# A change to a kernel

A Trainium2 kernel in raw Bass. Each change is traced through the code before it is run; then its result is given, and at the end why.

## The inputs

From the reference program:

~~~python
D_MODEL = 1024
BATCH = 1
SEQ = 256
DEPTH = 2
HEAD_DIM = 64
N_HEADS_A = 4
N_HEADS_B = 4
N_HEADS_C = 4
N_HEADS_D = 4
N_KV_D = 2
DIFF_DIM = HEAD_DIM // 2
IDX_HEADS = 8
IDX_DIM = 64
TOPK_MAX = 256
WINDOW = 128
BLOCK = 128
D_FF = 4 * D_MODEL
D_PLE = 256
ROPE_THETA = 10000.0
EPS = 1e-6
NEG_INF = -1e30
MIX_WIDTH = (N_HEADS_A + N_HEADS_B + N_HEADS_C + N_HEADS_D) * HEAD_DIM
SPLIT_WIDTHS = (
    N_HEADS_A * HEAD_DIM, N_HEADS_A * HEAD_DIM, N_HEADS_A * HEAD_DIM,
    IDX_HEADS * IDX_DIM, IDX_DIM, IDX_HEADS,
    N_HEADS_B * HEAD_DIM, N_HEADS_B * HEAD_DIM, N_HEADS_B * HEAD_DIM,
    N_HEADS_B,
    N_HEADS_C * HEAD_DIM, N_HEADS_C * HEAD_DIM, N_HEADS_C * HEAD_DIM,
    N_HEADS_D * HEAD_DIM, N_KV_D * HEAD_DIM, N_KV_D * HEAD_DIM,
)
D_IN = sum(SPLIT_WIDTHS)
ATTN_GROUPS = ((128, 1), (512, 4), (2048, 16))
N_GROUPS = len(ATTN_GROUPS)
HEADS_PER_GROUP = 6
N_ATTN_HEADS = N_GROUPS * HEADS_PER_GROUP
ATTN_WIDTH = N_ATTN_HEADS * HEAD_DIM
def setup_inputs(seed=0):
    out = dict(first_inputs(seed))
    for name, value in second_inputs(seed + 1).items():
        if name != "x":
            out[name + "_2"] = value
    return out
def setup_inputs(seed=0):
    import zlib
    import numpy as np
    out = dict(_drawn_inputs(seed))
    spreads = {}
    factors = {'lambda_q2': 5.467,
     'diff_subln': 2.851,
     'norm_pre_mlp': 2.765,
     'norm_post_mlp': 2.983,
     'rel_bias_2': 8.0,
     'b_in_2': 8.0,
     'sinks': 4.735}
    for name, (base, spread) in spreads.items():
        noise = np.random.default_rng([zlib.crc32(name.encode()), seed]).standard_normal(out[name].shape)
        drawn = base * np.exp(spread * noise) if base else spread * noise
        out[name] = __import__('jax').numpy.asarray(drawn.astype(out[name].dtype))
    for name, factor in factors.items():
        out[name] = (out[name] * factor).astype(out[name].dtype)
    return out
~~~

## The kernel

This version passes the check below. Parts that the changes do not touch are left out, as marked.

~~~python
import math
from contextlib import ExitStack
import numpy as np
import concourse.bass as bass
from concourse import mybir
F32 = mybir.dt.float32
F32R = mybir.dt.float32r
BF16 = mybir.dt.bfloat16
I32 = mybir.dt.int32
ALU = mybir.AluOpType
ACT = mybir.ActivationFunctionType
AX = mybir.AxisListType
P = 128
DM = 1024
S = 256
TILES = S // P
DEPTH = 2
KB = DM // P
# ... lines 19 to 23 left out
HD = 64
# ... lines 25 to 31 left out
B_Q, B_K, B_V, B_F = 1352, 1608, 1864, 2120
C_Q, C_K, C_V = 2124, 2380, 2636
D_Q, D_K, D_V = 2892, 3148, 3276
D_IN = 3404
# ... lines 36 to 42 left out
HG = 6
GROUPS = ((128, 1), (512, 4), (2048, 16))
# ... lines 45 to 54 left out
T_QK, T_JOB, T_MIX, T_N2, T_P, T_MLP, T_PX, TS1 = 4, 11, 30, 34, 38, 40, 56, 60
# ... lines 56 to 62 left out
SCALE = {"A": HD ** -0.5, "B": HD ** -0.5, "C": (HD // 2) ** -0.5, "D": HD ** -0.5, "E": HD ** -0.5}
# ... lines 64 to 76 left out
class Tally:
    def __init__(self, sem, per, credit=0, step=1):
        self.sem, self.per, self.credit, self.step = sem, per, credit, step
    def at(self, blk, layer, k):
        base = self.credit + (DEPTH * self.per[0] if blk else 0)
        return layer * (self.per[blk] * self.step) + (k + base) * self.step
def constants():
    i = np.arange(P)
    c = {}
    ident = np.eye(P, dtype=np.float32)
# ... lines 87 to 110 left out
    onehot = (np.arange(32)[:, None] == bucket[None]).astype(np.float32) * np.float32(HD ** 0.5)
    ok = np.concatenate([np.tile((dist >= 0) & (d <= w) & (d % s == 0), (HG, 1)) for w, s in GROUPS])
# ... lines 113 to 117 left out
def program(nc, a, out):
    bias_rows = nc.dram_tensor("bias_rows", (18, P, 512), F32, kind="Internal").ap()
    with ExitStack() as ctx:
        def sb(name, shape, dt=F32):
            return ctx.enter_context(nc.sbuf_tensor(name, shape, dt))
        def psum(name, shape):
            return ctx.enter_context(nc.psum_tensor(name, shape, F32))
        def sem(name):
            return ctx.enter_context(nc.semaphore(name))
# ... lines 127 to 129 left out
        X = sb("X", [P, TILES, DM])
# ... lines 131 to 137 left out
        arena = sb("arena", [P, 17100])
        def room(lo, *dims):
            n = int(np.prod(dims))
            ap = arena[:, lo:lo + n]
            if len(dims) == 1:
                return ap
            names = "abcd"[:len(dims)]
            kw = {names[i]: dims[i] for i in range(1, len(dims))}
            return ap.rearrange(f"p ({' '.join(names)}) -> p {' '.join(names)}", **kw)
        Z = room(0, TILES, D_IN)
# ... lines 148 to 183 left out
        ident = sb("ident", [P, P])
        identb = sb("identb", [P, P], BF16)
        maskb = sb("maskb", [P, 2, P], BF16)
        amask = sb("amask", [P, TILES, S], BF16)
        decay = sb("decay", [P, RH, 2, P])
        rowsb = decay[0:18].rearrange("p a b c -> p (a b c)")[:, 0:512]
        rowsb_of = lambda g: decay[HG * g:HG * g + HG].rearrange("p a b c -> p (a b c)")[:, 0:512]
        rot = sb("rot", [P, 2, TILES, P])
        cosd = sb("cosd", [P, TILES, 96])
        sind = sb("sind", [P, TILES, 96])
        freq = sb("freq", [P, 96])
        posi = sb("posi", [P, TILES], I32)
        posf = sb("posf", [P, TILES])
        small = sb("small", [P, 424])
# ... lines 198 to 206 stand in the diff
        IW = sb("IW", [P, TILES, IDX_HEADS])
        SCO = sb("SCO", [P, S])
        m8 = sb("m8", [P, 8])
        LF = sb("LF", [P, 5, TILES, 4])
        bns = sb("bns", [P, 4, 6])
        bna = sb("bna", [P, 4, 2])
        G = psum("G", [P, 4, 512])
        T = psum("T", [P, 2, 512])
        A = psum("A", [P, 2, 512])
        s_raw = [Tally(sem(f"s_raw{n}"), (UNITS1 // RAW, UNITS2 // RAW + more), step=16)
                 for n, more in enumerate((1, 1, FJ - 1, FJ - 1))]
# ... lines 218 to 221 left out
        s_evac = Tally(sem("s_evac"), (CH1, 29), credit=2)
# ... lines 223 to 225 left out
        s_x = Tally(sem("s_x"), (3, 2), credit=1)
        s_xh = Tally(sem("s_xh"), (3, 2), credit=1)
        s_ng = Tally(sem("s_ng"), (8, 0))
        s_sq = Tally(sem("s_sq"), (8, 0))
        s_ss = Tally(sem("s_ss"), (2, 0))
# ... lines 231 to 237 stand in the diff
        s_lg = Tally(sem("s_lg"), (2, 0))
        s_dot = Tally(sem("s_dot"), (3, 0))
# ... lines 240 to 252 left out
        s_pp = Tally(sem("s_pp"), (2, 0), credit=2)
# ... lines 254 to 261 left out
        s_yr = Tally(sem("s_yr"), (0, RH))
        s_sz = Tally(sem("s_sz"), (0, 8))
# ... lines 264 to 270 stand in the diff
        s_rot0 = sem("s_rot0")
        s_tab = sem("s_tab")
        s_ang = sem("s_ang")
        s_sin = sem("s_sin")
        s_bmm = sem("s_bmm")
        s_bvec = sem("s_bvec")
        s_brow = sem("s_brow")
        s_dec = sem("s_dec")
        s_seen = sem("s_seen")
        s_tile = sem("s_tile")
# ... lines 281 to 287 stand in the diff
                sp.wait_ge(s_lo.sem, s_lo.at(blk, L, u - RAW + 1))
                dst = raw[:, slot, 0:kb * cols].rearrange("p (k n) -> p k n", n=cols)
                return sp.dma_start(dst, src).then_inc(s_raw[slot].sem, 16)
# ... lines 291 to 308 stand in the diff
                    for c in range(2):
                        for k in range(2):
# ... lines 311 to 319 left out
                for n, name in enumerate(("norm_post_mix", "norm_post_mlp")):
                    sp.dma_start(gains[:, n:n + 1, :], a[name][bass.ds(L, 1), :].partition_broadcast(P)).then_inc(
                        s_gain.sem, 16)
                sp.dma_start(PB[:], a["p"][bass.ds(L, 1)].rearrange("l b (m p) d -> p (l b m) d", p=P)).then_inc(
# ... lines 324 to 342 left out
            sp.wait_ge(s_mix.sem, s_mix.at(0, DEPTH, 0))
            with sp.Fori(0, DEPTH) as L:
# ... lines 345 to 368 left out
                for n, name in enumerate(("ln1_g_2", "ln1_b_2")):
                    sp.dma_start(gains[:, n:n + 1, :], a[name][bass.ds(L, 1), :].partition_broadcast(P)).then_inc(
# ... lines 371 to 399 left out
                sp.wait_ge(s_x.sem, s_x.at(1, L, 1))
                for n, name in enumerate(("ln2_g_2", "ln2_b_2")):
                    sp.dma_start(gains[:, n:n + 1, :], a[name][bass.ds(L, 1), :].partition_broadcast(P)).then_inc(
                        s_gain.sem, 16)
            for m, done in enumerate((s_xh, s_x)):
                sp.wait_ge(done.sem, done.at(1, DEPTH, 0))
                sp.dma_start(out.rearrange("b (m p) d -> p (b m) d", p=P)[:, m], X[:, m]).then_inc(s_out, 16)
# ... lines 407 to 451 left out
        def _(pe):
# ... lines 453 to 507 left out
            def turn_ahead(blk, L, t, n):
                pe.wait_ge(s_xh.sem, s_xh.at(blk, L, n))
                row_turn(blk, L, t, 0)
            def first_chunk(blk, L, c, t, x, group=0):
                for m in range(TILES):
                    for k in range(2):
                        if (m, k) == (0, 1):
                            pe.wait_ge(s_x.sem, s_x.at(blk, L, x))
# ... lines 516 to 554 left out
            def pair_turn(L, q, kt):
                m = JOBS2[q][1]
                pe.wait_ge(s_exp.sem, s_exp.at(1, L, q + 1))
                pe.wait_ge(s_o.sem, s_o.at(1, L, q))
# ... lines 559 to 569 stand in the diff
                rows = slice(m * P, (m + 1) * P)
                if kind == "A":
# ... lines 572 to 575 left out
                if kind == "B":
                    pe.wait_ge(s_const3, 48)
                    pe.wait_ge(s_lf.sem, s_lf.at(0, L, 3))
                pe.wait_ge(s_exp.sem, s_exp.at(0, L, q - 1))
                for u in range(4):
                    if kind == "C":
                        qb, kb = 13 + u // 2, 15 + u // 2
                        part = slice(32 * (2 * x + u % 2), 32 * (2 * x + u % 2) + 32)
                    else:
                        qb, kb = {"A": (5 + u // 2, 7 + u // 2), "B": (9 + u // 2, 11 + u // 2),
                                  "D": (17 + u // 2, 19 + u // 2)}[kind]
                        part = slice(HD * (u % 2), HD * (u % 2) + HD)
# ... lines 588 to 603 left out
            def logits2(L, q):
# ... lines 605 to 607 left out
                for g in range(3):
                    for h in range(2):
                        part = slice(HD * h, HD * (h + 1))
# ... lines 611 to 614 left out
            def run_jobs(blk, L, jobs, t0, logits, probs, beside=None):
                for q in range(len(jobs) + 2):
# ... lines 617 to 622 left out
                    if 1 <= q <= len(jobs):
# ... lines 624 to 630 stand in the diff
                    pe.wait_ge(s_evac.sem, s_evac.at(0, L, c - 1))
                    chunk(0, L, 0, 2 * c, c % 2)
                zb = lambda col: [Z[:, m, col:col + P] for m in range(TILES)]
# ... lines 634 to 637 left out
                def dots(m, heads, n_dot):
                    n = (m + 1) * P
                    for h in heads:
                        part = slice(HD * (h % 2), HD * (h % 2) + HD)
# ... lines 642 to 694 left out
                pe.wait_ge(s_tfree.sem, s_tfree.at(0, L, T_N2))
# ... lines 696 to 716 left out
                pe.wait_ge(s_pp.sem, s_pp.at(0, L, 1))
# ... lines 718 to 721 left out
                pe.wait_ge(s_pp.sem, s_pp.at(0, L, 2))
                last_pair(0, L, [(U_PLE1 + 3 + k, XH, XL, UK * k, UK, bank_pair(0), k == 0, k == 1) for k in range(2)],
                          lambda: turn_ahead(0, L, TS1, 3))
            with pe.Fori(0, DEPTH) as L:
# ... lines 726 to 769 left out
                def outputs(h):
# ... lines 771 to 773 left out
                    nc.tensor.matmul(A[:, 1], SCT[:, h, S:S + P], v(1), start=False, stop=True).then_inc(s_ro.sem, 1)
# ... lines 775 to 846 left out
        def _(act):
            def act_(out_, in_, func, **kw):
                return nc.scalar.activation(out_, in_, func, **kw)
            def hi(blk, L, i, c):
# ... lines 851 to 853 left out
                act_(whi[:, c % PARTS, 0:n], raw[:, slot, 0:n], ACT.Copy).then_inc(s_hi.sem, 1)
# ... lines 855 to 869 left out
            def row_hi(blk, L, t, m, gain=None):
                for b in range(2):
                    tt = t + 2 * m + b
                    act.wait_ge(s_t.sem, s_t.at(blk, L, tt + 1))
                    src = T[:, tt % 2, :].rearrange("p (k s) -> p k s", s=P)
                    dst = XH[:, UK * b:UK * b + UK, m * P:(m + 1) * P]
                    if gain is None:
                        ins = act_(dst, src, ACT.Copy)
                    else:
                        for k in range(UK):
                            ins = act_(dst[:, k, :], src[:, k, :], ACT.Copy, scale=gain[:, UK * b + k:UK * b + k + 1])
                    ins.then_inc(s_thi.sem, 1)
# ... lines 882 to 888 left out
            def root(blk, L, k, norm, n, m=0):
                act.wait_ge(s_ms.sem, s_ms.at(blk, L, k))
                act_(stat[:, 1, norm, m:m + n], stat[:, 0, norm, m:m + n], ACT.Sqrt).then_inc(s_sd.sem, 1)
            def exps(blk, L, q, jobs, probs):
# ... lines 893 to 897 left out
                for u in range(4):
                    ins = act_(probs[:, q % 2, u, 0:n], logit(q, u)[:, 0:n], ACT.Exp, bias=nm[:, q, u:u + 1],
                               scale=SCALE[kind], accum_out=ls[:, q, u:u + 1])
                ins.then_inc(s_exp.sem, 1)
            def pair_exps(L, q):
                m = JOBS2[q][1]
                act.wait_ge(s_nm.sem, s_nm.at(1, L, q + 1))
                for h in range(2):
                    ins = act_(PR2[m][:, h], PR2[m][:, h], ACT.Exp, bias=nm[:, q, h:h + 1], scale=SCALE["E"],
                               accum_out=ls[:, q, h:h + 1])
                ins.then_inc(s_exp.sem, 1)
            def pair_copies(L, q):
                m = JOBS2[q][1]
                for kt in range(m + 1):
                    for h in range(2):
# ... lines 913 to 941 stand in the diff
                    ins = act_(room(12288, TILES, DM)[:, m], X[:, m, :], ACT.Square, accum_out=stat[:, 0, 0, m:m + 1])
                ins.then_inc(s_ss.sem, 1)
                root(0, L, 1, 0, 2)
                def project(i, c, cols=COLS):
                    act.wait_ge(s_used.sem, s_used.at(0, L, 4 * i + 2 * c + 2))
                    for m in range(TILES):
                        dst = Z[:, m, c * COLS:c * COLS + cols] if isinstance(i, int) else \
                            Z[:, m, bass.ds(i * 1024 + c * COLS, cols)]
                        src = pair(2 if c == CH1 - 1 else c % 2)[:, m, 0:cols]
                        ins = act_(dst, src, ACT.Copy, scale=stat[:, 2, 0, m:m + 1])
                    ins.then_inc(s_evac.sem, 1)
                act.wait_ge(s_rs.sem, s_rs.at(0, L, 1))
# ... lines 954 to 959 stand in the diff
                    act.wait_ge(s_rlf.sem, s_rlf.at(0, L, m))
                    dst = RL[:, heads[0]:heads[0] + len(heads), 0:n].rearrange("p (j b) s -> p b j s", b=2)
                    act_(dst, A[:, :, 0:nj * n].rearrange("p b (j s) -> p b j s", s=n), ACT.Relu).then_inc(s_rl.sem, 1)
# ... lines 963 to 972 left out
                act_(LF[:, 1], LF[:, 1], ACT.Exp).then_inc(s_lg.sem, 1)
# ... lines 974 to 976 left out
                act_(LF[:, 2], LF[:, 2], ACT.Ln).then_inc(s_lg.sem, 1)
# ... lines 978 to 993 left out
                turn_hi(0, L, 0, T_MIX + 2, UK, XH[:, UK:KB])
                def square(k, m, n, bank):
                    act_(room(8192, 2, TILES, COLS)[:, n, m], pair(bank)[:, m, :], ACT.Square,
# ... lines 997 to 999 left out
                square(2, 0, 0, 1)
# ... lines 1001 to 1013 stand in the diff
                ins.then_inc(s_ss.sem, 1)
                root(0, L, 5, 3, 2)
                act.wait_ge(s_rs.sem, s_rs.at(0, L, 2))
                def inner(i, j, used, bank=0):
                    act.wait_ge(s_used.sem, s_used.at(0, L, 4 * i + used))
                    for m in range(TILES):
                        ins = act_(H[:, m, :], pair(bank)[:, m, :], ACT.Relu, scale=stat[:, 2, 3, m:m + 1])
# ... lines 1021 to 1037 left out
                act_(PP[:, :, 0:COLS], pair(0), ACT.Copy).then_inc(s_pp.sem, 1)
# ... lines 1039 to 1050 left out
                act_(PP[:, :, COLS:DM], pair(0), ACT.Copy).then_inc(s_pp.sem, 1)
                hi(0, L, 0, U_PLE1 + 2)
                row_hi(0, L, T_PX, 1)
                his(0, L, 0, U_PLE1 + 3, U_PLE1 + 4)
                def sigmoid(n, m):
                    act_(SG[:, m], pair(1 - n)[:, m], ACT.Sigmoid).then_inc(s_sg.sem, 1)
                act.wait_ge(s_sgf.sem, s_sgf.at(0, L, 0))
                act.wait_ge(s_used.sem, s_used.at(0, L, U_PLE1 + 3))
                sigmoid(0, 0)
                sigmoid(0, 1)
# ... lines 1061 to 1070 stand in the diff
                hi(*nxt, 0, 1)
                row_hi(*nxt, 0, 1, gain)
            for L in range(DEPTH):
# ... lines 1074 to 1093 left out
                def gate(c, func, dst, src):
                    act.wait_ge(s_evac.sem, s_evac.at(1, L, c + 1))
                    act_(dst, src, func).then_inc(s_sz.sem, 1)
# ... lines 1097 to 1123 left out
                def inner2(i, j, used, bank=0):
                    act.wait_ge(s_used.sem, s_used.at(1, L, 4 * i + used))
                    act_(H2, pair(bank)[:, :, 0:256], ACT.Silu).then_inc(s_act.sem, 1)
# ... lines 1127 to 1141 left out
                if L + 1 < DEPTH:
                    hi(1, L + 1, 0, 0)
                    row_hi(1, L + 1, 0, 0)
                    hi(1, L + 1, 0, 1)
                root(1, L, 8, 3, 1, 1)
                if L + 1 < DEPTH:
                    row_hi(1, L + 1, 0, 1)
# ... lines 1149 to 1157 stand in the diff
            half = 16
            while half:
                for n in range(2):
                    v = lamv[:, n * 128:n * 128 + 64].rearrange("p (l d) -> p l d", d=32)
                    dst = v[:, :, 0:half] if half > 1 else lsum[:, 2 * n:2 * n + 2].unsqueeze(2)
                    ins = tt(dst, v[:, :, 0:half], v[:, :, half:2 * half], ALU.add)
                if half > 1:
# ... lines 1165 to 1179 stand in the diff
            pool.drain()
# ... lines 1181 to 1197 stand in the diff
                rope(pool, nc.gpsimd, RTP, A_K, 4, HD, 0).then_inc(s_prope.sem, 1)
                pool.drain()
# ... lines 1200 to 1206 left out
                rope(pool, nc.gpsimd, RTP, D_K, 2, HD, 0)
# ... lines 1208 to 1213 left out
            pool.wait_ge(s_bvec, 1)
            for g in range(3):
                pool.dma_start(bias_rows[g::3], rowsb_of(g).unsqueeze(1).to_broadcast([HG, P, 512])).then_inc(s_brow, 16)
            pool.wait_ge(s_brow, 48)
            pool.dma_start(decay[:], a["c_decay"]).then_inc(s_dec, 16)
            for L in range(DEPTH):
                def bias_tiles(j, free):
                    pool.wait_ge(*free)
                    pool.sem_inc(s_tile, 1)
# ... lines 1223 to 1228 left out
        def _(dve):
            tt, ts, stt = nc.vector.tensor_tensor, nc.vector.tensor_scalar, nc.vector.scalar_tensor_tensor
            def lo(blk, L, i, c):
                n, slot = size(blk, c), c % RAW
                dve.wait_ge(s_hi.sem, s_hi.at(blk, L, 4 * i + c + 1))
                tt(wlo[:, c % PARTS, 0:n], raw[:, slot, 0:n], whi[:, c % PARTS, 0:n].bitcast(F32),
                   ALU.subtract).then_inc(s_lo.sem, 1)
            def los(blk, L, i, *cs):
                for c in cs:
                    lo(blk, L, i, c)
# ... lines 1239 to 1258 left out
            def row_lo(blk, L, t, m, b, gain=None):
                tt_ = t + 2 * m + b
                dve.wait_ge(s_thi.sem, s_thi.at(blk, L, split_no(blk, tt_) + 1))
                src = T[:, tt_ % 2, :].rearrange("p (k s) -> p k s", s=P)
                hx, lx = (x[:, UK * b:UK * b + UK, m * P:(m + 1) * P] for x in (XH, XL))
                if gain is None:
                    ins = tt(lx, src, hx.bitcast(F32), ALU.subtract)
                else:
                    for k in range(UK):
                        ins = stt(out=lx[:, k, :], in0=src[:, k, :], scalar=gain[:, UK * b + k:UK * b + k + 1],
                                  in1=hx[:, k, :].bitcast(F32), op0=ALU.mult, op1=ALU.subtract)
                ins.then_inc(s_tfree.sem, 1)
            def row_los(blk, L, t, m, gain=None):
                for b in range(2):
                    row_lo(blk, L, t, m, b, gain)
            def mean(norm, n, width):
                return ts(stat[:, 0, norm, 0:n], stat[:, 0, norm, 0:n], 1.0 / width, EPS, ALU.mult, ALU.add)
            def row_mean(norm, m):
# ... lines 1277 to 1279 left out
                ts(st, st, 1.0 / DM, EPS, ALU.mult, ALU.add).then_inc(s_ms.sem, 1)
# ... lines 1281 to 1283 left out
            def prep(blk, L, q, jobs):
                kind, m, _ = jobs[q]
                n = (m + 1) * P
                dve.wait_ge(s_log.sem, s_log.at(blk, L, q + 1))
                g = G[:, 2 * (q % 2):2 * (q % 2) + 2, :].rearrange("p b (h s) -> p h b s", s=S)
# ... lines 1289 to 1300 stand in the diff
                if m == 0:
                    dve.wait_ge(s_br[j % 2].sem, s_br[j % 2].at(1, L, j // 2 + 1))
                dve.wait_ge(s_log.sem, s_log.at(1, L, q + 1))
                dve.sem_inc(s_seen, 1)
                for h in range(2):
                    bias = BR[j % 2][:, 3 * h:3 * h + 3, P * (1 - m):S].bitcast(F32)
                    nc.vector.tensor_tensor_reduce(PR2[m][:, h], logit_set(q, h), bias, 1.0, 2 * NEG, ALU.add, ALU.max,
                                                   mx[:, q, h:h + 1])
                dve.drain()
                ts(nm[:, q, 0:2], mx[:, q, 0:2], -SCALE["E"], None, ALU.mult).then_inc(s_nm.sem, 1)
            def pair_outputs(L, q):
# ... lines 1312 to 1315 left out
                tt(YA[:, m, 2 * j * HD:2 * (j + 1) * HD].rearrange("p (h d) -> p h d", h=2),
                   heads_out(q).rearrange("p (h d) -> p h d", h=2),
                   rl[:, q, 0:2].unsqueeze(2).to_broadcast([P, 2, HD]), ALU.mult).then_inc(s_o.sem, 1)
            def copy_turned(blk, L, q, jobs, t0, dst):
                kind, m, _ = jobs[q]
                w = 4 * P
                for kt in range(m + 1):
                    t = t0 + job_banks(jobs, q) + kt
                    dve.wait_ge(s_t.sem, s_t.at(blk, L, t + 1))
                    nc.vector.tensor_copy(dst[:, q % 2, kt, 0:w], T[:, t % 2, 0:w]).then_inc(s_tfree.sem, 1)
            def outputs(blk, L, q, jobs):
                kind, m, x = jobs[q]
                dve.wait_ge(s_pv.sem, s_pv.at(blk, L, q + 1))
                if kind == "D":
                    tt(ls[:, q, :], ls[:, q, :], es[:, q, :], ALU.add)
# ... lines 1331 to 1333 left out
                src = A[:, q % 2, 0:4 * HD].rearrange("p (u d) -> p u d", d=HD)
                by = rl[:, q, :].unsqueeze(2).to_broadcast([P, 4, HD])
                if kind != "C":
                    dst = Z[:, m, MIX0 + MIXCOL[kind]:MIX0 + MIXCOL[kind] + 4 * HD].rearrange("p (u d) -> p u d", d=HD)
# ... lines 1338 to 1344 stand in the diff
                dve.drain()
                two = CB.rearrange("p (h m d) -> p h m d", m=2, d=HD)
                tt(CO[:, m, :, :].rearrange("p (h x) d -> p h x d", x=2)[:, :, x, :], two[:, :, 0, :], two[:, :, 1, :], ALU.add).then_inc(s_o.sem, 1)
            def run_jobs(blk, L, jobs, t0, dst, beside=None):
                for q in range(len(jobs) + 2):
# ... lines 1350 to 1354 left out
                        outputs(blk, L, q - 2, jobs)
                    if beside:
# ... lines 1357 to 1392 stand in the diff
                tt(NG[:, m, cols], pair(bank)[:, m, :], gains[:, row, cols], ALU.mult).then_inc(s_ng.sem, 1)
            def add_normed(norm, m):
                dve.drain()
                for c in range(2):
                    xc = X[:, m, c * COLS:(c + 1) * COLS]
# ... lines 1398 to 1411 stand in the diff
                rope(dve, nc.vector, RT, A_IQ, 9, HD, 0)
                ts(IW[:], Z[:, :, A_IW:A_IW + IDX_HEADS], IDX_HEADS ** -0.5 * HD ** -0.5, None, ALU.mult)
                dve.drain()
                for r in range(2):
                    ins = nc.vector.tensor_copy(DUP[:, :, r * HD:(r + 1) * HD], Z[:, :, A_IK:A_IK + HD])
                ins.then_inc(s_rope.sem, 1)
                los(0, L, 0, 8, 9, 10)
# ... lines 1419 to 1437 left out
                def mask(m):
# ... lines 1439 to 1441 left out
                    ts(sc, sc, TAKEN / 2, NEG, ALU.is_gt, ALU.mult)
                    dve.drain()
# ... lines 1444 to 1452 stand in the diff
                        ts(LF[:, 3], LF[:, 0], 0.0, None, ALU.min)
                        return
                    dve.wait_ge(s_lg.sem, s_lg.at(0, L, step))
                    if step == 1:
                        ts(LF[:, 2], LF[:, 1], 1.0, None, ALU.add).then_inc(s_lf.sem, 1)
                        return
                    tt(LF[:, 3], LF[:, 3], LF[:, 2], ALU.subtract)
                    dve.drain()
                    ts(LF[:, 4], LF[:, 3], -1.0 / SCALE["B"], None, ALU.mult).then_inc(s_lf.sem, 1)
# ... lines 1462 to 1472 left out
                def beside(q):
                    if q == 0:
                        lo(0, L, 0, 13)
                    elif q == 3:
                        dve.wait_ge(s_evac.sem, s_evac.at(0, L, CH1))
                        rope(dve, nc.vector, RT, D_Q, 4, HD, 0).then_inc(s_rope.sem, 1)
# ... lines 1479 to 1489 left out
                nc.vector.tensor_reduce(stat[:, 0, 1, :], CS.rearrange("p m h d -> p (m h) d"), AX.X, ALU.add)
                dve.drain()
                mean(1, 8, HD).then_inc(s_ms.sem, 1)
# ... lines 1493 to 1495 left out
                tt(co, co, stat[:, 2, 1, :].unsqueeze(2).to_broadcast([P, 8, HD]), ALU.mult)
                dve.drain()
# ... lines 1498 to 1504 stand in the diff
                lo(0, L, 0, U_OUT + 3)
# ... lines 1506 to 1508 left out
                row_mean(2, 0)
# ... lines 1510 to 1525 stand in the diff
                dve.drain()
                def inner(i, j, bank=0):
                    dve.wait_ge(s_act.sem, s_act.at(0, L, i + j + 1))
                    for m in range(TILES):
                        ins = stt(out=H[:, m, :], in0=pair(bank)[:, m, :], scalar=stat[:, 2, 3, m:m + 1], in1=H[:, m, :],
# ... lines 1531 to 1561 left out
                row_los(0, L, T_PX, 1)
                los(0, L, 0, U_PLE1 + 3, U_PLE1 + 4)
                def gated_add(n, m):
# ... lines 1565 to 1570 left out
                    return tt(X[:, m, cols], X[:, m, cols], TMP[:, m], ALU.add)
# ... lines 1572 to 1578 stand in the diff
                row_lo(*nxt, 0, 0, 1, gain)
                gated_add(1, 1).then_inc(s_x.sem, 1)
                lo(*nxt, 0, 1)
                row_los(*nxt, 0, 1, gain)
            for L in range(DEPTH):
                def project(i, c, dst, cols=COLS):
# ... lines 1585 to 1587 left out
                    tt(dst, pair(bank)[:, :, 0:cols], BIN[:, c % 2, 0:cols].unsqueeze(1).to_broadcast([P, TILES, cols]),
                       ALU.add).then_inc(s_evac.sem, 1)
# ... lines 1590 to 1598 left out
                tt(ZV[:, :, 0:256], pair(0)[:, :, 256:512], half[:, :, 256:512], ALU.add).then_inc(s_evac.sem, 1)
# ... lines 1600 to 1633 left out
                def decayed(h):
                    dve.wait_ge(s_sc.sem, s_sc.at(1, L, h + 1))
                    tt(SCT[:, h, 0:S], A[:, h % 2, 0:S], decay[:, h].rearrange("p a b -> p (a b)"), ALU.mult)
                    tt(SCT[:, h, S:S + P], A[:, h % 2, S:S + P], decay[:, h, 0], ALU.mult).then_inc(s_sd2.sem, 1)
# ... lines 1638 to 1646 left out
                def normalise(h):
# ... lines 1648 to 1655 left out
                    ts(stat[:, 0, h % 2, 0:2], b[:, :, 1], LN_EPS, None, ALU.add).then_inc(s_ms.sem, 1)
# ... lines 1657 to 1690 left out
                for n in range(2):
# ... lines 1692 to 1695 left out
                    tt(mc, mc, TMP2, ALU.add).then_inc(s_m.sem, 1)
# ... lines 1697 to 1709 left out
                def row_spread(norm, m):
# ... lines 1711 to 1713 left out
                    ts(stat[:, 0, norm, m:m + 1], bna[:, m, 1:2], LN_EPS, None, ALU.add).then_inc(s_ms.sem, 1)
                def row_norm(k, norm, m):
# ... lines 1716 to 1724 left out
                    ins.then_inc((s_xh, s_x)[m].sem, 1)
# ... lines 1726 to 1789 left out
~~~

## The check

Each version is built for the chip and then run in the instruction-level simulator with its race detector on. The run must end, and the outputs must be finite and agree with the reference within bounds. A version can fail by a data race, a semaphore race, a deadlock, NaN or inf, wrong values, a read of memory that it has not written, or a refusal by the build. The simulator fills memory that was never written with NaN and refuses most reads of bytes that still belong to an earlier tile. The race detector takes semaphore waits and drains, with what follows from them, as order. Queue order serves between TensorE's matmuls and transposes, except in the row-tile case below; on another engine it does not order a compute instruction's write after an earlier compute instruction's read, whatever the distance. It also counts as data races, when nothing orders them, two engines on one PSUM bank and 32-partition quadrant, reads included; two matmuls from different row tiles of one tiling mode into one bank and quadrant; and two Pool instructions in which different Q7 cores both read or both write the same 16 partitions, the cores being counted from each operand's start partition. A wait on an engine's compute instruction covers its earlier compute instructions. Most reads of SBUF or PSUM bytes last written under another tensor's name are refused, padding included.

## Change 1, to the kernel above

~~~diff
--- before.py
+++ after.py
@@ -198,9 +198,8 @@
         bforget, sink = small[:, 0:8], small[:, 8:16]
         subln, lamv, lamc = small[:, 16:144], small[:, 144:400], small[:, 400:404]
         lsum, lam = small[:, 404:408], small[:, 408:410]
-        cur = sb("cur", [P, 90])
+        sink8 = sb("sink8", [P, 8])
         pre = sb("pre", [P, 2, DEPTH, KB])
-        prec = sb("prec", [P, 2, KB])
         stat = sb("stat", [P, 3, 5, 8])
         mx, nm, ls = (sb(n, [P, 12, 4]) for n in ("mx", "nm", "ls"))
         rl, es, ds_ = (sb(n, [P, 12, 4]) for n in ("rl", "es", "ds_"))
@@ -231,7 +230,7 @@
         s_ms = Tally(sem("s_ms"), (7, 8))
         s_sd = Tally(sem("s_sd"), (7, 8))
         s_rs = Tally(sem("s_rs"), (2, 0))
-        s_cur = Tally(sem("s_cur"), (2, 0))
+        s_cur = sem("s_cur")
         s_rope = Tally(sem("s_rope"), (2, 0))
         s_prope = Tally(sem("s_prope"), (3, 0))
         s_lf = Tally(sem("s_lf"), (3, 0))
@@ -264,7 +263,12 @@
         s_m = Tally(sem("s_m"), (0, 2))
         s_yb = Tally(sem("s_yb"), (0, 4))
         s_xin = sem("s_xin")
+        s_xin1 = sem("s_xin1")
+        s_gin = sem("s_gin")
+        s_pret = sem("s_pret")
+        s_pre = sem("s_pre")
         s_const = sem("s_const")
+        s_lamin = sem("s_lamin")
         s_const2 = sem("s_const2")
         s_const3 = sem("s_const3")
         s_bconst = sem("s_bconst")
@@ -281,7 +285,11 @@
         s_le = sem("s_le")
         s_out = sem("s_out")
         block = ctx.enter_context(nc.Block())
-        N_CONST, N_CONST2 = 7, 4
+        relb, onehot = arena[0:32, 7600:7618], arena[0:32, 7680:8192]
+        ok = arena[0:18, 8192:9216].rearrange("p (a b) -> p a b", a=2)
+        masks = room(9216, 2, P)
+        turns, part = room(9500, TILES, 96), room(9700, TILES, 96)
+        rowgain = arena[0:2 * DEPTH * KB, 9900:10028]
         @block.sync
         def _(sp):
             def unit(blk, L, u, src, kb, cols, slot):
@@ -291,18 +299,14 @@
             def rows(w, L, r0, kb, c0, cols):
                 return w[bass.ds(L, 1), r0:r0 + kb * P, :][:, :, bass.ds(c0, cols)].rearrange(
                     "l (k p) n -> p (l k) n", p=P)
-            def const(dst, src, sem_=s_const):
+            def first(dst, src, sem_):
                 sp.dma_start(dst, src).then_inc(sem_, 16)
-            with nc.allow_non_contiguous_dma(reason="small parameters"):
-                const(freq[:], a["c_freq"].partition_broadcast(P))
-                const(posi[:], a["positions"].rearrange("b (m p) -> p (b m)", p=P))
-                const(X[:], a["x"].rearrange("b (m p) d -> p (b m) d", p=P), s_xin)
-                const(ident[:], a["c_ident"], s_xin)
-                for n, name in enumerate(("norm_pre_mix", "norm_pre_mlp")):
-                    const(pre[:, n], a[name].rearrange("l (k p) -> p l k", p=P), s_xin)
-                for n, name in enumerate(("lambda_q1", "lambda_k1", "lambda_q2", "lambda_k2")):
-                    const(lamv[:, n * 64:n * 64 + 64], a[name].rearrange("l n -> (l n)").partition_broadcast(P))
-                const(lamc, a["c_lam"].partition_broadcast(P))
+            xrows = a["x"].rearrange("b (m p) d -> p (b m) d", p=P)
+            first(ident[:], a["c_ident"], s_xin)
+            first(X[:, 0], xrows[:, 0], s_xin)
+            for n, name in enumerate(("norm_pre_mix", "norm_pre_mlp")):
+                first(rowgain[n * DEPTH * KB:(n + 1) * DEPTH * KB], a[name].rearrange("l (k p) -> (l k) p", p=P), s_gin)
+            first(X[:, 1], xrows[:, 1], s_xin1)
             with sp.Fori(0, DEPTH) as L:
                 w = a["w_in"]
                 with sp.Fori(0, 3) as i:
@@ -559,11 +563,7 @@
                 for h in range(2):
                     t = T2_JOB + job_banks(JOBS2, q) + 2 * kt + h
                     transposes(1, L, 0, t, [PR2[m][:, h, g, kt * P:(kt + 1) * P] for g in range(3)])
-            pe.wait_ge(s_bconst, 48)
-            nc.tensor.matmul(T[0:18, 0, :], arena[0:32, 256:274], arena[0:32, 512:1024], start=True, stop=True).then_inc(s_bmm, 1)
             pe.sem_inc(s_used.sem, s_used.credit)
-            pe.wait_ge(s_xin, 64)
-            pe.wait_ge(s_bvec, 1)
             def logits1(L, q):
                 kind, m, x = JOBS1[q]
                 n = (m + 1) * P
@@ -624,7 +624,12 @@
                         job_turn(blk, L, q - 1, jobs, t0, probs)
                     if q >= 2:
                         job_outputs(blk, L, q - 2, jobs, t0)
+            pe.wait_ge(s_xin, 32)
+            pe.wait_ge(s_gin, 32)
+            nc.tensor.transpose(A[:, 0, 0:2 * DEPTH * KB], rowgain, ident[0:2 * DEPTH * KB, 0:2 * DEPTH * KB]).then_inc(s_pret, 1)
             turn_ahead(0, 0, 0, 0)
+            pe.wait_ge(s_bconst, 48)
+            nc.tensor.matmul(A[0:18, 1, :], relb, onehot, start=True, stop=True).then_inc(s_bmm, 1)
             with pe.Fori(0, DEPTH) as L:
                 first_chunk(0, L, 0, 0, 0)
                 for c in range(1, 4):
@@ -913,29 +918,22 @@
                         t = T2_JOB + job_banks(JOBS2, q) + 2 * kt + h
                         act.wait_ge(s_t.sem, s_t.at(1, L, t + 1))
                         act_(PT2[m][:, h, kt], T[:, t % 2, 0:384], ACT.Copy).then_inc(s_tfree.sem, 1)
-            def const(dst, src, sem_=s_const2):
-                act.dma_start(dst, src).then_inc(sem_, 16)
             with nc.allow_non_contiguous_dma(reason="small parameters"):
-                const(arena[0:32, 256:274], a["rel_bias_2"], s_bconst)
-                const(arena[0:32, 512:1024], a["c_onehot"], s_bconst)
-                const(arena[0:18, 1024:2048].rearrange("p (a b) -> p a b", a=2), a["c_ok"], s_bconst)
-                const(room(0, 2, P), a["c_masks"])
-                const(bforget, a["b_forget"].rearrange("l n -> (l n)").partition_broadcast(P))
-                const(sink, a["sinks"].rearrange("l n -> (l n)").partition_broadcast(P))
-                const(subln, a["diff_subln"].rearrange("l n -> (l n)").partition_broadcast(P))
+                for dst, src in ((relb, "rel_bias_2"), (onehot, "c_onehot"), (ok, "c_ok")):
+                    act.dma_start(dst, a[src]).then_inc(s_bconst, 16)
             act.sem_inc(s_exp.sem, s_exp.credit)
-            act.wait_ge(s_tab, 1)
-            act_(lsum, lsum, ACT.Exp).then_inc(s_le, 1)
-            act.wait_ge(s_ang, 1)
-            act_(cosd[:], sind[:], ACT.Sin, scale=0.5)
-            act.drain()
-            act_(sind[:], sind[:], ACT.Sin).then_inc(s_sin, 1)
-            act.wait_ge(s_xin, 64)
+            act.wait_ge(s_pre, 1)
+            row_hi(0, 0, 0, 0, pre[:, 0, 0])
             hi(0, 0, 0, 0)
-            act.wait_ge(s_cur.sem, s_cur.at(0, 0, 1))
-            row_hi(0, 0, 0, 0, prec[:, 0])
             hi(0, 0, 0, 1)
-            row_hi(0, 0, 0, 1, prec[:, 0])
+            row_hi(0, 0, 0, 1, pre[:, 0, 0])
+            def tables():
+                act.wait_ge(s_tab, 1)
+                act_(lsum, lsum, ACT.Exp).then_inc(s_le, 1)
+                act.wait_ge(s_ang, 1)
+                act_(cosd[:], sind[:], ACT.Sin, scale=0.5)
+                act.drain()
+                act_(sind[:], sind[:], ACT.Sin).then_inc(s_sin, 1)
             for L in range(DEPTH):
                 act.wait_ge(s_x.sem, s_x.at(0, L, 0))
                 for m in range(TILES):
@@ -954,6 +952,8 @@
                 for c in range(3):
                     his(0, L, 0, 2 * c + 2, 2 * c + 3)
                     project(0, c)
+                    if (L, c) == (0, 1):
+                        tables()
                 def relus(n_dot, m, heads):
                     n, nj = (m + 1) * P, len(heads) // 2
                     act.wait_ge(s_dot.sem, s_dot.at(0, L, n_dot))
@@ -1001,13 +1001,13 @@
                 square(2, 0, 1, 0)
                 root(0, L, 3, 2, 1, 0)
                 hi(0, L, 0, U_MLP)
-                row_hi(0, L, T_N2, 0, prec[:, 1])
+                row_hi(0, L, T_N2, 0, pre[:, 1, L])
                 act.wait_ge(s_used.sem, s_used.at(0, L, U_OUT + 4))
                 square(2, 1, 0, 1)
                 square(2, 1, 1, 0)
                 root(0, L, 4, 2, 1, 1)
                 hi(0, L, 0, U_MLP + 1)
-                row_hi(0, L, T_N2, 1, prec[:, 1])
+                row_hi(0, L, T_N2, 1, pre[:, 1, L])
                 act.wait_ge(s_x.sem, s_x.at(0, L, 1))
                 for m in range(TILES):
                     ins = act_(room(12288, TILES, DM)[:, m], X[:, m, :], ACT.Square, accum_out=stat[:, 0, 3, m:m + 1])
@@ -1061,10 +1061,8 @@
                 act.wait_ge(s_sgf.sem, s_sgf.at(0, L, 1))
                 act.wait_ge(s_half.sem, s_half.at(0, L, 3))
                 sigmoid(1, 0)
-                nxt, gain = ((0, L + 1), prec[:, 0]) if L + 1 < DEPTH else ((1, 0), None)
+                nxt, gain = ((0, L + 1), pre[:, 0, L + 1]) if L + 1 < DEPTH else ((1, 0), None)
                 hi(*nxt, 0, 0)
-                if gain is not None:
-                    act.wait_ge(s_cur.sem, s_cur.at(0, L + 1, 1))
                 row_hi(*nxt, 0, 0, gain)
                 act.wait_ge(s_used.sem, s_used.at(0, L, U_PLE1 + 5))
                 sigmoid(1, 1)
@@ -1149,9 +1147,21 @@
         @block.gpsimd
         def _(pool):
             tt, ts = nc.gpsimd.tensor_tensor, nc.gpsimd.tensor_scalar
+            def const(dst, src, sem_):
+                pool.dma_start(dst, src).then_inc(sem_, 16)
+            with nc.allow_non_contiguous_dma(reason="small parameters"):
+                const(freq[:], a["c_freq"].partition_broadcast(P), s_const)
+                const(posi[:], a["positions"].rearrange("b (m p) -> p (b m)", p=P), s_const)
+                for n, name in enumerate(("lambda_q1", "lambda_k1", "lambda_q2", "lambda_k2")):
+                    const(lamv[:, n * 64:n * 64 + 64], a[name].rearrange("l n -> (l n)").partition_broadcast(P), s_lamin)
+                const(lamc, a["c_lam"].partition_broadcast(P), s_lamin)
+                const(masks, a["c_masks"], s_const2)
+                const(bforget, a["b_forget"].rearrange("l n -> (l n)").partition_broadcast(P), s_const2)
+                const(sink, a["sinks"].rearrange("l n -> (l n)").partition_broadcast(P), s_const2)
+                const(subln, a["diff_subln"].rearrange("l n -> (l n)").partition_broadcast(P), s_const2)
             for dst, src in ((tri, "c_tri"), (causal, "c_causal"), (rot[:], "c_rot")):
-                pool.dma_start(dst, a[src]).then_inc(s_const3, 16)
-            pool.wait_ge(s_const, 16 * N_CONST)
+                const(dst, a[src], s_const3)
+            pool.wait_ge(s_lamin, 80)
             for n in range(2):
                 tt(lamv[:, n * 128:n * 128 + 64], lamv[:, n * 128:n * 128 + 64], lamv[:, n * 128 + 64:n * 128 + 128], ALU.mult)
             pool.drain()
@@ -1165,15 +1175,16 @@
                     pool.drain()
                 half //= 2
             ins.then_inc(s_tab, 1)
-            part = room(2900, TILES, 96)
             pool.wait_ge(s_le, 1)
             tt(lam, lsum[:, 0:2], lsum[:, 2:4], ALU.subtract)
             pool.drain()
             tt(lam, lam, lamc[:, 0:2], ALU.add)
-            pool.wait_ge(s_const2, 16 * N_CONST2)
+            pool.wait_ge(s_const2, 64)
+            ts(sink8[:], sink, 1.0 / SCALE["D"], None, ALU.mult)
             for n in range(DEPTH):
                 ts(subln[:, n * HD:(n + 1) * HD], subln[:, n * HD:(n + 1) * HD], lamc[:, 2 + n:3 + n], None, ALU.mult)
             pool.drain()
+            pool.sem_inc(s_cur, 1)
             pool.sem_inc(s_pp.sem, s_pp.credit)
             pool.wait_ge(s_sin, 1)
             tt(part, cosd[:], cosd[:], ALU.mult)
@@ -1181,17 +1192,7 @@
             ts(cosd[:], part, -2.0, 1.0, ALU.mult, ALU.add)
             ts(sind[:, :, 0:32], sind[:, :, 0:32], -1.0, None, ALU.mult)
             ts(sind[:, :, 64:80], sind[:, :, 64:80], -1.0, None, ALU.mult).then_inc(s_rot0, 1)
-            pool.wait_ge(s_xin, 64)
             for L in range(DEPTH):
-                pool.wait_ge(s_pp.sem, s_pp.at(0, L, 0))
-                nc.gpsimd.tensor_copy(prec[:], pre[:, :, bass.ds(L, 1), :].rearrange("p n l k -> p (n l) k")).then_inc(
-                    s_cur.sem, 1)
-                nc.gpsimd.tensor_copy(cur[:, 0:4], bforget[:, bass.ds(L * 4, 4)])
-                nc.gpsimd.tensor_copy(cur[:, 4:8], sink[:, bass.ds(L * 4, 4)])
-                nc.gpsimd.tensor_copy(cur[:, 12:13], lam[:, bass.ds(L, 1)])
-                nc.gpsimd.tensor_copy(cur[:, 16:80], subln[:, bass.ds(L * HD, HD)])
-                pool.drain()
-                ts(cur[:, 8:12], cur[:, 4:8], 1.0 / SCALE["D"], None, ALU.mult).then_inc(s_cur.sem, 1)
                 pool.wait_ge(s_evac.sem, s_evac.at(0, L, 1))
                 rope(pool, nc.gpsimd, RTP, A_Q, 4, HD, 0)
                 pool.drain()
@@ -1289,12 +1290,12 @@
                 nc.vector.tensor_reduce(mx[:, q, :].rearrange("p (h b) -> p h b", b=2), g[:, :, :, 0:n], AX.X, ALU.max)
                 dve.drain()
                 if kind == "D":
-                    tt(mx[:, q, :], mx[:, q, :], cur[:, 8:12], ALU.max)
+                    tt(mx[:, q, :], mx[:, q, :], sink8[:, 4 * L:4 * L + 4], ALU.max)
                     dve.drain()
                 ins = ts(nm[:, q, :], mx[:, q, :], -SCALE[kind], None, ALU.mult)
                 if kind == "D":
                     dve.drain()
-                    ins = tt(ds_[:, q, :], cur[:, 4:8], nm[:, q, :], ALU.add)
+                    ins = tt(ds_[:, q, :], sink[:, 4 * L:4 * L + 4], nm[:, q, :], ALU.add)
                 ins.then_inc(s_nm.sem, 1)
             def pair_prep(L, q):
                 _, m, j = JOBS2[q]
@@ -1338,7 +1339,7 @@
                     tt(dst, src, by, ALU.mult).then_inc(s_o.sem, 1)
                     return
                 odd = rl[:, q, :].rearrange("p (h m) -> p h m", m=2)[:, :, 1]
-                ts(odd, odd, cur[:, 12:13], -1.0, ALU.mult, ALU.mult)
+                ts(odd, odd, lam[:, L:L + 1], -1.0, ALU.mult, ALU.mult)
                 dve.drain()
                 both = CB.rearrange("p (u d) -> p u d", d=HD)
                 tt(both, src, by, ALU.mult)
@@ -1357,36 +1358,39 @@
                         beside(q)
             for t in (s_lo, s_tfree, s_evac, s_rlf, s_o, s_sgf):
                 dve.sem_inc(t.sem, t.credit)
-            dve.wait_ge(s_const, 16 * N_CONST)
-            nc.vector.tensor_copy(posf[:], posi[:])
-            dve.drain()
-            turns = room(2700, TILES, 96)
-            for m in range(TILES):
-                ts(sind[:, m, :], freq[:], posf[:, m:m + 1], None, ALU.mult)
-            dve.drain()
-            magic = 12582912.0
-            ts(turns, sind[:], 1.0 / (2 * math.pi), magic, ALU.mult, ALU.add)
-            dve.drain()
-            ts(turns, turns, magic, None, ALU.subtract)
-            c1 = 6.28125
-            c2 = float(np.float32(round((2 * math.pi - c1) * 2 ** 21) / 2 ** 21))
-            for c in (c1, c2, 2 * math.pi - c1 - c2):
-                dve.drain()
-                stt(out=sind[:], in0=turns, scalar=-c, in1=sind[:], op0=ALU.mult, op1=ALU.add)
-            dve.drain()
-            ts(sind[:], sind[:], 3.1415925, -3.1415925, ALU.min, ALU.max).then_inc(s_ang, 1)
-            dve.wait_ge(s_const2, 16 * N_CONST2)
-            ok = arena[0:18, 1024:2048].rearrange("p (a b) -> p a b", a=2)
-            dve.wait_ge(s_bmm, 1)
-            tt(rowsb, T[0:18, 0, :], ok[:, 0], ALU.mult)
-            dve.drain()
-            tt(rowsb, rowsb, ok[:, 1], ALU.add).then_inc(s_bvec, 1)
-            nc.vector.tensor_copy(maskb[:], room(0, 2, P))
-            dve.wait_ge(s_xin, 64)
+            dve.wait_ge(s_xin, 32)
+            dve.sem_inc(s_xh.sem, 1)
+            dve.wait_ge(s_pret, 1)
+            nc.vector.tensor_copy(pre[:].rearrange("p n l k -> p (n l k)"), A[:, 0, 0:2 * DEPTH * KB]).then_inc(s_pre, 1)
+            dve.wait_ge(s_xin1, 16)
+            dve.sem_inc(s_x.sem, 1)
             nc.vector.tensor_copy(identb[:], ident[:])
             dve.drain()
-            dve.sem_inc(s_xh.sem, 1)
-            dve.sem_inc(s_x.sem, 1)
+            def angles():
+                dve.wait_ge(s_const, 32)
+                nc.vector.tensor_copy(posf[:], posi[:])
+                dve.drain()
+                for m in range(TILES):
+                    ts(sind[:, m, :], freq[:], posf[:, m:m + 1], None, ALU.mult)
+                dve.drain()
+                magic = 12582912.0
+                ts(turns, sind[:], 1.0 / (2 * math.pi), magic, ALU.mult, ALU.add)
+                dve.drain()
+                ts(turns, turns, magic, None, ALU.subtract)
+                c1 = 6.28125
+                c2 = float(np.float32(round((2 * math.pi - c1) * 2 ** 21) / 2 ** 21))
+                for c in (c1, c2, 2 * math.pi - c1 - c2):
+                    dve.drain()
+                    stt(out=sind[:], in0=turns, scalar=-c, in1=sind[:], op0=ALU.mult, op1=ALU.add)
+                dve.drain()
+                ts(sind[:], sind[:], 3.1415925, -3.1415925, ALU.min, ALU.max).then_inc(s_ang, 1)
+            def bias_vectors():
+                dve.wait_ge(s_bmm, 1)
+                tt(rowsb, A[0:18, 1, :], ok[:, 0], ALU.mult)
+                dve.drain()
+                tt(rowsb, rowsb, ok[:, 1], ALU.add).then_inc(s_bvec, 1)
+                dve.wait_ge(s_const2, 64)
+                nc.vector.tensor_copy(maskb[:], masks)
             def times_gain(L, norm, row, m, n, bank):
                 cols = slice(n * COLS, (n + 1) * COLS)
                 dve.wait_ge(s_sq.sem, s_sq.at(0, L, 2 * (norm - 2) + 2 * m + n + 1))
@@ -1398,14 +1402,20 @@
                     ins = stt(out=xc, in0=NG[:, m, c * COLS:(c + 1) * COLS], scalar=stat[:, 2, norm, m:m + 1],
                               in1=xc, op0=ALU.mult, op1=ALU.add)
                 ins.then_inc((s_xh, s_x)[m].sem, 1)
-            row_los(0, 0, 0, 0, prec[:, 0])
+            row_los(0, 0, 0, 0, pre[:, 0, 0])
             los(0, 0, 0, 0, 1)
-            row_los(0, 0, 0, 1, prec[:, 0])
+            row_los(0, 0, 0, 1, pre[:, 0, 0])
             for L in range(DEPTH):
                 dve.wait_ge(s_ss.sem, s_ss.at(0, L, 1))
                 mean(0, 2, DM).then_inc(s_ms.sem, 1)
                 invert(0, L, 1, 0, 2).then_inc(s_rs.sem, 1)
-                los(0, L, 0, *range(2, 8))
+                los(0, L, 0, 2, 3)
+                if L == 0:
+                    angles()
+                los(0, L, 0, 4, 5)
+                if L == 0:
+                    bias_vectors()
+                los(0, L, 0, 6, 7)
                 dve.wait_ge(s_evac.sem, s_evac.at(0, L, 3))
                 dve.wait_ge(s_rot0, 1)
                 dve.wait_ge(s_const3, 48)
@@ -1444,9 +1454,9 @@
                     tt(amask[:, m, 0:n], sc, causal[:, m, 0:n], ALU.min).then_inc(s_am.sem, 1)
                 def gates(step):
                     if step == 0:
-                        dve.wait_ge(s_cur.sem, s_cur.at(0, L, 2))
+                        dve.wait_ge(s_cur, 1)
                         dve.wait_ge(s_evac.sem, s_evac.at(0, L, 5))
-                        tt(LF[:, 0], Z[:, :, B_F:B_F + 4], cur[:, 0:4].unsqueeze(1).to_broadcast([P, TILES, 4]), ALU.add)
+                        tt(LF[:, 0], Z[:, :, B_F:B_F + 4], bforget[:, 4 * L:4 * L + 4].unsqueeze(1).to_broadcast([P, TILES, 4]), ALU.add)
                         dve.drain()
                         stt(out=LF[:, 1], in0=LF[:, 0], scalar=-1.0, in1=LF[:, 0], op0=ALU.mult,
                             op1=ALU.min).then_inc(s_lf.sem, 1)
@@ -1498,7 +1508,7 @@
                 c0 = MIX0 + MIXCOL["C"]
                 for m in range(TILES):
                     ins = tt(Z[:, m, c0:c0 + 256].rearrange("p (h d) -> p h d", d=HD), CO[:, m],
-                             cur[:, 16:80].unsqueeze(1).to_broadcast([P, 4, HD]), ALU.mult)
+                             subln[:, L * HD:(L + 1) * HD].unsqueeze(1).to_broadcast([P, 4, HD]), ALU.mult)
                 ins.then_inc(s_mix.sem, 1)
                 lo(0, L, 0, U_OUT + 2)
                 turn_lo(0, L, 0, T_MIX + 2, UK, XH[:, UK:KB], XL[:, UK:KB])
@@ -1510,16 +1520,16 @@
                 invert(0, L, 3, 2, 1, 0)
                 add_normed(2, 0)
                 lo_half(0, L, U_MLP, 0)
-                row_lo(0, L, T_N2, 0, 0, prec[:, 1])
+                row_lo(0, L, T_N2, 0, 0, pre[:, 1, L])
                 lo_half(0, L, U_MLP, 1)
-                row_lo(0, L, T_N2, 0, 1, prec[:, 1])
+                row_lo(0, L, T_N2, 0, 1, pre[:, 1, L])
                 times_gain(L, 2, 0, 1, 0, 1)
                 times_gain(L, 2, 0, 1, 1, 0)
                 row_mean(2, 1)
                 invert(0, L, 4, 2, 1, 1)
                 add_normed(2, 1)
                 lo(0, L, 0, U_MLP + 1)
-                row_los(0, L, T_N2, 1, prec[:, 1])
+                row_los(0, L, T_N2, 1, pre[:, 1, L])
                 dve.wait_ge(s_ss.sem, s_ss.at(0, L, 2))
                 mean(3, 2, DM).then_inc(s_ms.sem, 1)
                 invert(0, L, 5, 3, 2).then_inc(s_rs.sem, 1)
@@ -1572,7 +1582,7 @@
                 gated_add(0, 0)
                 gated_add(0, 1)
                 gated_add(1, 0).then_inc(s_xh.sem, 1)
-                nxt, gain = ((0, L + 1), prec[:, 0]) if L + 1 < DEPTH else ((1, 0), None)
+                nxt, gain = ((0, L + 1), pre[:, 0, L + 1]) if L + 1 < DEPTH else ((1, 0), None)
                 lo_half(*nxt, 0, 0)
                 row_lo(*nxt, 0, 0, 0, gain)
                 lo_half(*nxt, 0, 1)
~~~

### Trace

1. The diff, in order.
- `cur` and `prec` go, and `sink8` [P,8] comes. `s_cur` becomes a plain semaphore. `s_xin1`, `s_gin`, `s_pret`, `s_pre` and `s_lamin` are new.
- Staging views in `arena`: `relb` 7600-7618, `onehot` 7680-8192, `ok` 8192-9216, `masks` 9216-9472, `turns` 9500-9692, `part` 9700-9892, `rowgain` 9900-10028.
- SP loads `ident`, X in two halves, and the gains as rows.
- PE drops its early waits, transposes `rowgain` into A bank 0, and runs the bias matmul into A bank 1.
- ACT loads three constants, starts on `s_pre`, and moves `tables()` after `project(0, 1)`.
- Pool loads the other constants, adds `sink8`, and drops the per-layer copies.
- DVE reads `sink8`, `sink`, `lam`, `bforget`, `subln` and `pre` directly, and runs `angles()` and `bias_vectors()` between `los` calls.

2. DMA counts. `s_xin` gets ident and X[:,0], 32, and both waits are 32. `s_gin` gets 2 x 16 = 32. `s_xin1` gets 16. `s_const` gets freq and posi, 32. `s_lamin` gets four lambdas and `lamc`, 80. `s_const2` gets masks, bforget, sink and subln, 64. `s_bconst` gets 48. Each wait takes the full total, so no partial count can satisfy it. The Trainium skill's DMA page says only the full count means landed, and these meet that.

3. Gain path. `rowgain` has 2*2*8 = 32 rows: n=0 fills rows 0-15 and n=1 rows 16-31, with row l*8+k holding 128 contiguous values. The transpose with `ident[0:32, 0:32]` gives A[:,0,0:32], column n*16+l*8+k. DVE copies that to `pre` as `(n l k)`, the same order. `pre[:, 0, 0]` is [P,8], so `gain[:, k:k+1]` is legal. ACT waits `s_pre`. Does DVE's `row_los` read `pre` too early? `dve.drain()` after the `identb` copy precedes it, and `row_lo` also waits for ACT's `s_thi`.

4. X halves. `dve.sem_inc(s_xh.sem, 1)` follows the wait for X[:,0]; `turn_ahead` needs `s_xh.at(0,0,0)` = 1, and PE itself also waits 32. `s_x` rises after X[:,1] lands, and `first_chunk` waits `s_x.at(0,0,0)` = 1 at (m,k) = (0,1), before the second row's turns. ACT's squares wait the same value. All closed.

5. Is `identb` now written after `s_xh` and `s_x` rise? Yes, so those no longer cover it. Its bf16 uses are in the attention jobs. PE needs wlo units 0 and later before those, each released by `s_lo` on DVE instructions behind the copy and its drain. The order survives.

6. PSUM A. The transpose writes bank 0 and the bias matmul bank 1; DVE's copy reads bank 0 while PE may write bank 1, so there is no shared bank. The next writers of A are the indexer dots, whose inputs are the roped A_IQ and `DUP`. DVE increments `s_rope` after `bias_vectors()`, which holds the last read of A[0:18,1]. `project` for c = 0..2 uses `pair(0)` and `pair(1)`; `pair(2)` is only the last chunk. The exact wait ahead of `dots` is left out, but its operands come from that rope. T is no longer touched by the bias, so PE's dropped `s_bvec` wait has nothing left there to protect.

7. `maskb` was covered by the removed order through `s_xh`. Now it is written in `bias_vectors()`, after `s_const2` reaches 64. Its job users follow `s_rope` and later DVE increments, and a wait on those covers the earlier copy.

8. Does moving `tables()` form a cycle? ACT issues `his(2,3)`, `project(0,0)`, `his(4,5)`, `project(0,1)`, then waits `s_tab` and `s_ang`. `s_tab` comes from Pool after `s_lamin` alone. DVE reaches `angles()` after `los 2,3`, needing `s_hi` for units already issued, plus `s_const`. `project(0,1)` needs PE's units 2 and 3, whose lo parts precede `angles()`. DVE then does `los 4,5` (his 4,5 precede the tables), `bias_vectors()` (PE's early `s_bmm`, `s_const2`), and `los 6,7`, whose `his` ACT issues after the tables. Pool gets `s_le`, then `s_sin`, and raises `s_rot0`; DVE waits for that only after `s_evac` 3. No arc goes back.

9. Pool. After `s_const2`, `sink8` and scaled `subln` are written, then `pool.drain()` and `pool.sem_inc(s_cur, 1)`; `lam` precedes that drain. DVE's `gates(0)` waits `s_cur` 1 before `bforget[:, 4*L:4*L+4]`, and every later job read sits behind it in DVE's stream. L is a Python index in that loop, so L=1 reads columns 4-7, `lam[:,1:2]` and `subln[:,64:128]`; the same values `cur` used to carry, `sink8` being sink / SCALE as before.

10. The removed `s_pp.at(0, L, 0)` wait guarded the overwrite of `prec`, which is gone. Layer 1's first rope still waits `s_evac.at(0,1,1)`, an ACT increment after both PP copies. The `s_pp` credit of 2 stands before `s_rot0`, which leads through DVE to ACT's later increments, so the wait of 3 has one reading.

11. Arena staging. The seven ranges do not overlap each other, and Z ends at 2*3404 = 6808, so `project` into Z cannot hit them; the old places at 0-3100 would have been hit. `room(12288, ...)` is clear. `room(8192, ...)` for the later squares overlaps `ok` through `rowgain`, but runs after the mix, long after DVE's, PE's and Pool's reads. Could `RTP` or another early room lie in 7600-10028? Pool's rope starts after `s_rot0` with nothing ordering it after DVE's read of `masks` and `ok`. Those definitions are left out, and no printed line shows an overlap.

12. Angle code keeps its drains: each `turns` or `sind` update has one before it, ACT waits `s_ang`, and `part` is Pool's own after `s_sin`. `rowsb` goes into `decay`; Pool's DMAs wait `s_bvec` and reload `decay` after `s_brow` 48. Pool has no PSUM operand. Operands elsewhere are F32 in SBUF, with one PSUM input at most in the `rowsb` product and the `pre` copy.

13. Forecast. No fault follows from the printed lines. The riskiest new access is `bias_vectors()` reading A bank 1 and the arena staging late; the `s_rope` increment behind it in DVE's order closes the PSUM side. The arena placement against unseen rooms is the residual doubt. The version is expected to pass.

Verdict before the run: it passes the check (chance of passing: 77 in 100).

### Result

The version failed with a data race.

~~~text
RaceCondition: Single-core race (core 0)
READ(sind) without proper synchronization with prior op WRITE(sind) which is Pool instruction #39, but this READ is only synchronized with Pool instructions through #37.
Prior Instruction I-7101 :  PL TensorScalarPtr out=[dt.float32@sind_set:[[192, 128], [96, 2], [1, 32]]] in=[dt.float32@sind_set:[[192, 128], [96, 2], [1, 32]], -1] op0=AluOpType.mult reverse0=False op1=AluOpType.bypass reverse1=False apply_transpose=False is_tensor_scalar_addr=False is_scalar_tensor_tensor=False is_tensor_tensor_scan=False negate_second_output=False 
Current Instruction I-7104 :  PL TensorTensor wait:S[s_evac]>=3 out=[dt.float32@gains_set+1152:[[2048, 128], [64, 8], [1, 32]]] in=[dt.float32@arena_set+32:[[17100, 128], [3404, 2], [64, 4], [1, 32]], dt.float32@sind_set:[[192, 128], [96, 2], [0, 4], [1, 32]]] op=AluOpType.mult 
~~~

## Trying a fix

The message sets Pool's write #39, the `sind[:, :, 0:32]` negation (I-7101), against Pool's read in I-7104, which waits `s_evac` >= 3: credit 2 plus 1, so layer 0's `rope` on A_Q. That read is ordered only through #37. After the printed `pool.drain()` behind the `part` product come the `cosd` update and two `sind` negations; no drain follows. `s_rot0` informs DVE, and Pool never waits on it. `s_evac` comes from ACT, which waited for nothing from those writes. The change removed the layer-head copies and, with them, the `pool.drain()` before this rope. A repair must finish Pool's `sind[:, :, 0:32]` write before its first rope. A drain at the layer head also stands between layer 0's last rope and layer 1's first reuse of RTP.

~~~diff
--- before.py
+++ after.py
@@ -1194,4 +1194,5 @@
             ts(sind[:, :, 64:80], sind[:, :, 64:80], -1.0, None, ALU.mult).then_inc(s_rot0, 1)
             for L in range(DEPTH):
+                pool.drain()
                 pool.wait_ge(s_evac.sem, s_evac.at(0, L, 1))
                 rope(pool, nc.gpsimd, RTP, A_Q, 4, HD, 0)
~~~

The drain stands behind the `cosd` update and both `sind` negations and ahead of every read by Pool's ropes, in each layer. It changes no count and takes no space, and it waits only for Pool's own earlier work, so it adds no cycle between engines. The remaining risk is a second fault hidden by this one: the arena staging against rooms whose definitions are left out, or an order that the removed `s_cur` and `s_pp` waits supplied. A pass is likely. Chance of passing: 83 in 100.

The patched version passed the check.

The run confirms that a drain at the layer head clears the reported race. It may add more order than needed: one drain just before the loop would serve the message, and the RTP reason for a drain in layer 1 is a guess at left-out lines. "`s_evac` comes from ACT" is half true, since DVE raises the credit of 2.

## Why change 1 failed

The check's rule decides the case: outside TensorE, queue order alone does not order an engine's read after its own write. Before the change, the drain ahead of `ts(cur[:, 8:12], ...)` covered the tables. Harm on a chip is unclear: the Trainium skill's GPSIMD page reports stale reads across different cores, while both operands here span 128 partitions, the same core for each, and no chip run is shown, so the drain may matter only to the check.

The trace in hindsight. Step 10 left the gap. It accounted for the removed `s_pp` wait and checked layer 1's first rope, but it never listed the `pool.drain()` in the same deleted block or asked what holds layer 0's first rope. Step 12 stated "Angle code keeps its drains" and stopped at "`part` is Pool's own after `s_sin`", without following `sind` and `cosd` on to the rope.

The printed diff shows it: after the change, `ts(sind[:, :, 64:80], ...)` is followed directly by the `L` loop, a wait on `s_evac.at(0, L, 1)` and `rope`. Step 8 had already placed `project(0,0)` ahead of the tables, so that wait could not imply the table writes.

Step 9 followed the drain that precedes the `sind` writes and did not look past it. Step 11 took the missing order as given in "Pool's rope starts after `s_rot0`": Pool raises `s_rot0`, and no printed Pool line waits on it, so only queue order stands there. Step 13's "No fault follows from the printed lines" is false for the same reason. Step 12's "Operands elsewhere are F32 in SBUF" is false as well, though the failure does not turn on it: `posi` is I32, and `identb` and `maskb` are BF16.

To carry over. When a change deletes a block on an engine other than TensorE, list the drains in it as well as its waits. For each access left above the gap, find the drain or wait that still stands before the first later access on that same engine that conflicts with it.
